# A change to a kernel

A Trainium2 kernel in Tile. Each change is traced through the code before it is run; then its result is given, and at the end why.

## The inputs

From the reference program:

~~~python
D_MODEL = 1024
BATCH = 1
SEQ = 2048
DEPTH = 1
MIX_WIDTH = D_MODEL
CONV_WIDTH = MIX_WIDTH // 2
SGU_WIDTH = MIX_WIDTH - CONV_WIDTH
HEAD_DIM = 64
CONV_HEADS = CONV_WIDTH // HEAD_DIM
SGU_HEADS = SGU_WIDTH // HEAD_DIM
CONV_K = 3
CHUNK = 128
IN_COLS = 3 * CONV_WIDTH + 2 * SGU_WIDTH
D_FF = ((8 * D_MODEL // 3 + 255) // 256) * 256
N_MOD = 6
EPS = 1e-6
kernel_name = "hybrid_shortconv_chunked_sgu_adaln"
_first_inputs = setup_inputs
_narrow_inputs = setup_inputs
_drawn_inputs = setup_inputs
def setup_inputs(seed: int = 0) -> dict:
    key = jax.random.key(seed)
    ks = jax.random.split(key, 20)
    f32 = jnp.float32
    nrm = lambda k, shape, scale: jax.random.normal(k, shape, f32) * scale
    gain = lambda k, shape: 1.0 + 0.02 * jax.random.normal(k, shape, f32)
    return {
        "x": nrm(ks[0], (BATCH, SEQ, D_MODEL), 1.0),
        "c": nrm(ks[1], (BATCH, D_MODEL), 1.0),
        "w_mod": nrm(ks[2], (DEPTH, D_MODEL, N_MOD * D_MODEL), D_MODEL ** -0.5),
        "b_mod": nrm(ks[3], (DEPTH, N_MOD * D_MODEL), 0.01),
        "norm_mix": gain(ks[4], (DEPTH, D_MODEL)),
        "w_in": nrm(ks[5], (DEPTH, D_MODEL, IN_COLS), D_MODEL ** -0.5),
        "conv_w": nrm(ks[6], (DEPTH, CONV_K, CONV_WIDTH), CONV_K ** -0.5),
        "v_norm": gain(ks[7], (DEPTH, SGU_WIDTH)),
        "w_s": nrm(ks[8], (DEPTH, SGU_HEADS, CHUNK, CHUNK), CHUNK ** -0.5),
        "b_s": gain(ks[9], (DEPTH, SGU_HEADS, CHUNK)),
        "out_norm_a": gain(ks[10], (DEPTH, CONV_WIDTH)),
        "out_norm_b": gain(ks[11], (DEPTH, SGU_WIDTH)),
        "w_out": nrm(ks[12], (DEPTH, MIX_WIDTH, D_MODEL), MIX_WIDTH ** -0.5),
        "norm_ffn": gain(ks[13], (DEPTH, D_MODEL)),
        "w_up": nrm(ks[14], (DEPTH, D_MODEL, 2 * D_FF), D_MODEL ** -0.5),
        "w_down": nrm(ks[15], (DEPTH, D_FF, D_MODEL), D_FF ** -0.5),
        "norm_final": gain(ks[16], (D_MODEL,)),
    }
def setup_inputs(seed=0):
    import zlib
    import numpy as np
    out = dict(_first_inputs(seed))
    spreads = {}
    factors = {'b_mod': 3.433,
     'norm_mix': 3.884,
     'v_norm': 8.0,
     'b_s': 8.0,
     'out_norm_a': 7.032,
     'out_norm_b': 7.067,
     'norm_ffn': 4.388,
     'norm_final': 2.906}
    for name, (base, spread) in spreads.items():
        noise = np.random.default_rng([zlib.crc32(name.encode()), seed]).standard_normal(out[name].shape)
        drawn = base * np.exp(spread * noise) if base else spread * noise
        out[name] = __import__('jax').numpy.asarray(drawn.astype(out[name].dtype))
    for name, factor in factors.items():
        out[name] = (out[name] * factor).astype(out[name].dtype)
    return out
def setup_inputs(seed=0):
    out = dict(_narrow_inputs(seed))
    wider = {'v_norm': 6.12, 'b_s': 4.27, 'out_norm_a': 3.33, 'out_norm_b': 3.36, 'norm_final': 3.24}
    for name, times in wider.items():
        mean = out[name].mean()
        out[name] = (mean + times * (out[name] - mean)).astype(out[name].dtype)
    return out
def setup_inputs(seed=0):
    import zlib
    import numpy as np
    out = dict(_drawn_inputs(seed))
    spreads = {}
    factors = {}
    for name, (base, spread) in spreads.items():
        noise = np.random.default_rng([zlib.crc32(name.encode()), seed]).standard_normal(out[name].shape)
        drawn = base * np.exp(spread * noise) if base else spread * noise
        out[name] = __import__('jax').numpy.asarray(drawn.astype(out[name].dtype))
    for name, factor in factors.items():
        out[name] = (out[name] * factor).astype(out[name].dtype)
    return out
~~~

## The kernel

This version passes the check below.

~~~python
from contextlib import ExitStack
import concourse.bass as bass
import concourse.tile as tile
from concourse import mybir
from concourse.masks import make_identity
from concourse._compat import with_exitstack
F32 = mybir.dt.float32
F32R = mybir.dt.float32r
AF = mybir.ActivationFunctionType
ALU = mybir.AluOpType
P = 128
S = 2048
D = 1024
CW = 512
FF = 2816
HD = 64
NH = 8
Q = 512
NQ = S // Q
NB = 2
QB = NQ // NB
KT = D // P
CT = CW // P
NJ = FF // P
EPS = 1e-6
HS = 0.375 ** 0.2
V_NMIX, V_NFFN, V_NFIN, V_ONA, V_ONB, V_CW, V_BMOD, V_BS = 0, 8, 16, 24, 28, 32, 44, 92
NVEC = 100
U_CONV, U_V, U_U, U_OUT, U_FF = 0, 12, 16, 20, 28
NU = U_FF + 3 * NJ
@with_exitstack
def trunk_kernel(
    ctx: ExitStack,
    tc: tile.TileContext,
    xT: bass.AP,
    crow: bass.AP,
    wpair: bass.AP,
    wmodT: bass.AP,
    vecs: bass.AP,
    vnorm: bass.AP,
    wsT: bass.AP,
    wts: bass.AP,
    outT: bass.AP,
):
    nc = tc.nc
    const = ctx.enter_context(tc.tile_pool(name="const", bufs=1))
    pool = ctx.enter_context(tc.tile_pool(name="pool", bufs=1))
    psum = ctx.enter_context(tc.tile_pool(name="psum", bufs=8, space=bass.MemoryType.PSUM))
    def ps_tile(name):
        return psum.tile([P, Q], F32, tag="ps", name=name)
    def hi_lo_tile(name):
        return pool.tile([P, 2, Q], F32R, tag="hT", name=name, bufs=16)
    def quad(tag, name, bufs, dt=F32):
        return pool.tile([P, 4, Q], dt, tag=tag, name=name, bufs=bufs)
    def tmp(name):
        return pool.tile([P, Q], F32, tag="t", name=name, bufs=6)
    cb = const.tile([P, D], F32, name="cb")
    vec = const.tile([P, NVEC], F32, name="vec")
    ones_d = const.tile([P, P], F32, name="ones_d")
    nc.vector.memset(ones_d, 1.0 / D)
    ones_c = const.tile([P, P], F32, name="ones_c")
    nc.vector.memset(ones_c, 1.0 / CW)
    eps_t = const.tile([P, 1], F32, name="eps_t")
    nc.vector.memset(eps_t, EPS * HS ** -2)
    ident = const.tile([P, P], F32, name="ident")
    make_identity(nc, ident)
    def vcol(i):
        return vec[:, i:i + 1]
    def rsqrt_into(r, ms, n):
        nc.scalar.activation(r, ms, AF.Abs_reciprocal_sqrt, bias=eps_t, scale=HS ** -2)
        y = tmp("y")[:, :n]
        a = tmp("a")[:, :n]
        nc.vector.tensor_mul(y, r, r)
        nc.vector.scalar_tensor_tensor(out=y, in0=ms, scalar=EPS, in1=y, op0=ALU.add, op1=ALU.mult)
        nc.vector.scalar_tensor_tensor(
            out=a, in0=y, scalar=-10.0 / 3.0 * HS ** 2, in1=y, op0=ALU.add, op1=ALU.mult
        )
        nc.vector.scalar_tensor_tensor(out=r, in0=a, scalar=5.0 * HS ** 4, in1=r, op0=ALU.add, op1=ALU.mult)
    def square_into(acc, src, first, add=None):
        if first:
            nc.scalar.activation(acc, src, AF.Square)
        else:
            sq = tmp("sq")[:, :src.shape[-1]]
            nc.scalar.activation(sq, src, AF.Square)
            (add or nc.vector).tensor_add(acc, acc, sq)
    def acc_tile(name):
        return pool.tile([P, Q], F32, tag="acc", name=name, bufs=3)
    def rms_rows(sums, ones, name, ms=None):
        n = sums[0].shape[-1]
        ms = (ms or ps_tile(f"ms_{name}"))[:, :n]
        for k, s in enumerate(sums):
            nc.tensor.matmul(ms, ones, s, start=k == 0, stop=k == len(sums) - 1)
        return rms_finish(ms, n, name)
    def rms_finish(ms, n, name):
        r = pool.tile([P, Q], F32, tag="R", name=f"R_{name}", bufs=2)[:, :n]
        rsqrt_into(r, ms, n)
        return r
    def split(dst, src, sub=None):
        nc.scalar.copy(dst[:, 0, :], src)
        (sub or nc.vector).tensor_sub(dst[:, 1, :], src, dst[:, 0, :].bitcast(F32))
    def weight_tile(name):
        return pool.tile([P, 2, 1024], F32R, tag="w", name=f"w_{name}", bufs=5)
    def weight(u, name, sub=None):
        raw = pool.tile([P, 1024], F32, tag="raw", name=f"raw_{name}", bufs=3)
        nc.sync.dma_start(raw, wts[u])
        w = weight_tile(name)
        split(w, raw, sub)
        return w
    def mm3(ps, l_hi, l_lo, r_hi, r_lo, start, stop):
        nc.tensor.matmul(ps, l_hi, r_hi, start=start, stop=False)
        nc.tensor.matmul(ps, l_hi, r_lo, start=False, stop=False)
        nc.tensor.matmul(ps, l_lo, r_hi, start=False, stop=stop)
    mod = const.tile([P, 48], F32, name="mod")
    gain = const.tile([P, 2, KT], F32, name="gain")
    def modulation(t, w):
        nc.vector.scalar_tensor_tensor(
            out=w, in0=w, scalar=1.0, in1=cb, op0=ALU.mult, op1=ALU.mult, accum_out=mod[:, t:t + 1]
        )
        nc.vector.tensor_add(mod[:, t:t + 1], mod[:, t:t + 1], vcol(V_BMOD + t))
    def gains(i, g0, kt):
        nc.vector.scalar_tensor_tensor(
            out=gain[:, i, kt:kt + 1], in0=mod[:, 24 * i + 8 + kt:24 * i + 9 + kt], scalar=1.0,
            in1=vcol(g0 + kt), op0=ALU.add, op1=ALU.mult,
        )
    todo = list(range(16, 48))
    def more_modulation(n):
        for _ in range(min(n, len(todo))):
            t = todo.pop(0)
            raw = pool.tile([P, 1024], F32, tag="raw", name=f"wm_{t}", bufs=3)
            nc.sync.dma_start(raw, wmodT[t - 16])
            modulation(t, raw)
            if 32 <= t < 40:
                gains(1, V_NFFN, t - 32)
    def scaled(dst, src, r, i, kt):
        nc.vector.scalar_tensor_tensor(
            out=dst, in0=src, scalar=gain[:, i, kt:kt + 1], in1=r, op0=ALU.mult, op1=ALU.mult
        )
    def shifted(u, i, kt, name):
        sh = mod[:, 24 * i + kt:24 * i + kt + 1]
        h = hi_lo_tile(f"h_{name}")
        nc.scalar.activation(h[:, 0, :], u, AF.Identity, bias=sh)
        nc.vector.scalar_tensor_tensor(
            out=h[:, 1, :], in0=u, scalar=sh, in1=h[:, 0, :].bitcast(F32), op0=ALU.add, op1=ALU.subtract
        )
        return h
    def modulated(src, r, i, kt, name):
        u = tmp(f"u_{name}")
        scaled(u, src, r, i, kt)
        return shifted(u, i, kt, name)
    def load_x_tile(q, kt):
        xt = pool.tile([P, Q], F32, tag="xin", name=f"xin_{q}_{kt}", bufs=8)
        nc.sync.dma_start(xt, xT[q, :, kt, :])
        return xt
    def load_x(q):
        return [load_x_tile(q, kt) for kt in range(KT)]
    def x_squares(q, xs, add=None):
        acc = acc_tile(f"sx_{q}")
        for kt in range(KT):
            square_into(acc, xs[kt], kt == 0, add)
        return acc
    halo = const.tile([P, CT, 2], F32, name="halo")
    nc.vector.memset(halo, 0.0)
    ws_sb = const.tile([P, NH, P], F32, name="ws_sb")
    vn_b = const.tile([P, CW], F32, name="vn_b")
    def sgu_consts():
        nc.sync.dma_start(ws_sb, wsT)
        nc.gpsimd.affine_select(
            out=ws_sb, in_=ws_sb, compare_op=ALU.is_ge, fill=0.0, base=0,
            pattern=[[0, NH], [1, P]], channel_multiplier=-1,
        )
        nc.sync.dma_start(vn_b, vnorm.partition_broadcast(P))
    def project(ps, w, hq, sl=slice(0, Q)):
        for kt in range(KT):
            ksl = slice(kt * P, kt * P + P)
            mm3(ps, w[:, 0, ksl], w[:, 1, ksl], hq[kt][:, 0, sl], hq[kt][:, 1, sl], kt == 0, kt == KT - 1)
    class Conv:
        def __init__(self, b):
            self.b = b
            self.ya = None
        def gate(self, ct, i, cg, hc, bg):
            b = self.b
            if self.ya is None:
                self.ya = [quad("x1", f"ya_{b}_{k}", 4) for k in range(QB)]
                self.acc = [acc_tile(f"sa_{b}_{k}") for k in range(QB)]
            cgs = tmp(f"cg_{b}_{ct}_{i}")
            nc.scalar.copy(cgs, cg)
            z = pool.tile([P, Q + 2], F32, tag="xin", name=f"z_{b}_{ct}_{i}", bufs=8)
            nc.vector.tensor_copy(z[:, 0:2], halo[:, ct, :])
            nc.vector.tensor_mul(z[:, 2:], hc, cgs)
            nc.vector.tensor_copy(halo[:, ct, :], z[:, Q:Q + 2])
            t = tmp(f"cv_{b}_{ct}_{i}")
            nc.scalar.mul(t, z[:, 0:Q], vcol(V_CW + ct))
            for k in (1, 2):
                nc.vector.scalar_tensor_tensor(
                    out=t, in0=z[:, k:k + Q], scalar=vcol(V_CW + 4 * k + ct), in1=t,
                    op0=ALU.mult, op1=ALU.add,
                )
            y = self.ya[i][:, ct, :]
            nc.vector.tensor_mul(y, bg, t)
            square_into(self.acc[i], y, ct == 0)
        def normalise(self, i):
            r = rms_rows([self.acc[i]], ones_c, f"a{self.b}_{i}")
            for ct in range(CT):
                nc.vector.tensor_mul(self.ya[i][:, ct, :], self.ya[i][:, ct, :], r)
        def split(self, i):
            return [scaled_split(self.ya[i][:, ct, :], vcol(V_ONA + ct), f"ya_{self.b}_{i}_{ct}")
                    for ct in range(CT)]
        def unit(self, u, sub=None):
            return weight(U_CONV + u, f"c{self.b}_{u}", sub)
        def first(self, n):
            m = n - n % 3
            return [(u, i) for us in (range(m), range(m, n)) for i in range(QB) for u in us]
        def ps(self, u, i):
            return ps_tile(f"c{self.b}_{u}_{i}")
        def rest(self, u0, pss, hT, extra):
            for u in range(u0, 3 * CT):
                w = self.unit(u)
                row = []
                for i in range(QB):
                    ps = self.ps(u, i)
                    project(ps, w, hT[i])
                    row.append(ps)
                pss.append(row)
                extra()
                if u % 3 == 2:
                    for i in range(QB):
                        self.gate(u // 3, i, *[row[i] for row in pss])
                    pss = []
    def scaled_split(src, col, name):
        h = hi_lo_tile(name)
        nc.scalar.mul(h[:, 0, :], src, col)
        nc.vector.scalar_tensor_tensor(
            out=h[:, 1, :], in0=src, scalar=col, in1=h[:, 0, :].bitcast(F32), op0=ALU.mult, op1=ALU.subtract
        )
        return h
    def token_rms(t, name):
        n = Q // P
        ms = pool.tile([P, n], F32, tag="ms", name=f"ms_{name}", bufs=2)
        for c in range(n):
            sq = tmp(f"sq_{name}")
            nc.scalar.activation(sq, t[:, c, :], AF.Square, accum_out=ms[:, c:c + 1])
        nc.vector.tensor_scalar_mul(ms, ms, 1.0 / CW)
        r = pool.tile([P, n], F32, tag="rt", name=f"rt_{name}", bufs=2)
        rsqrt_into(r, ms, n)
        return r
    def token_major(hq, ws, out, name, after=lambda c: None):
        for c in range(Q // P):
            ps = ps_tile(f"{name}_{c}")
            csl = slice(c * P, c * P + P)
            for kt in range(KT):
                h, w = hq[kt], ws[kt // 2]
                ksl = slice((kt % 2) * CW, (kt % 2) * CW + CW)
                mm3(ps, h[:, 0, csl], h[:, 1, csl], w[:, 0, ksl], w[:, 1, ksl], kt == 0, kt == KT - 1)
            nc.scalar.activation(out[:, c, :], ps, AF.Gelu_apprx_tanh)
            after(c)
    def spatial_gate(u, vn, name):
        pss = []
        for hp in range(NH // 2):
            ps = ps_tile(f"mx_{name}_{hp}").rearrange("p (h c d) -> p h c d", h=2, d=HD)
            for k in range(2):
                h = 2 * hp + k
                dsl = slice(h * HD, h * HD + HD)
                nc.tensor.matmul(ps[:, k], ws_sb[:, h, :], vn[:, :, dsl], start=True, stop=True)
            for k in range(2):
                h = 2 * hp + k
                dsl = slice(h * HD, h * HD + HD)
                nc.vector.scalar_tensor_tensor(
                    out=u[:, :, dsl], in0=ps[:, k], scalar=vcol(V_BS + h), in1=u[:, :, dsl],
                    op0=ALU.add, op1=ALU.mult,
                )
        r = token_rms(u, f"y_{name}")
        for c in range(Q // P):
            nc.vector.tensor_scalar_mul(u[:, c, :], u[:, c, :], r[:, c:c + 1])
    def channel_major(y, name):
        out = []
        for ct in range(CT):
            ps = ps_tile(f"tr_{name}_{ct}")
            for c in range(Q // P):
                csl = slice(c * P, c * P + P)
                nc.tensor.transpose(ps[:, csl], y[:, c, ct * P:ct * P + P], ident)
            out.append(scaled_split(ps, vcol(V_ONB + ct), f"yb_{name}_{ct}"))
        return out
    def mixer(b, hT, conv):
        wv = [weight(U_V + k, f"v{b}_{k}") for k in range(4)]
        vn = []
        for i in range(QB):
            v = quad("x1", f"v_{b}_{i}", 4)
            def after(c):
                if i == 0 and c in (1, 2):
                    conv.normalise(c - 1)
                if i == 0:
                    more_modulation(2)
            token_major(hT[i], wv, v, f"v{b}_{i}", after)
            r = token_rms(v, f"v{b}_{i}")
            for c in range(Q // P):
                nc.vector.scalar_tensor_tensor(
                    out=v[:, c, :], in0=v[:, c, :], scalar=r[:, c:c + 1], in1=vn_b, op0=ALU.mult, op1=ALU.mult
                )
            vn.append(v)
        more_modulation(len(todo))
        wu = [weight(U_U + k, f"u{b}_{k}") for k in range(4)]
        us = [quad("g", f"u_{b}_{i}", 3) for i in range(QB)]
        y = []
        token_major(hT[0], wu, us[0], f"u{b}_0")
        spatial_gate(us[0], vn[0], f"{b}_0")
        y.append(conv.split(0))
        def after(c):
            if c == 2:
                y[0] += channel_major(us[0], f"{b}_0")
        token_major(hT[1], wu, us[1], f"u{b}_1", after)
        spatial_gate(us[1], vn[1], f"{b}_1")
        y.append(conv.split(1))
        return y, lambda: channel_major(us[1], f"{b}_1")
    def out_proj(b, y, late):
        xq = [[quad("x1", f"x1_{b}_{i}_{k}", 4) for k in range(2)] for i in range(QB)]
        for k in range(2):
            for i in range(QB):
                nc.sync.dma_start(xq[i][k], xT[b * QB + i, :, 4 * k:4 * k + 4, :])
        nxt["xq"] = xq
        x1 = [[xq[i][dt // 4][:, dt % 4, :] for dt in range(KT)] for i in range(QB)]
        acc = [acc_tile(f"s1_{b}_{i}") for i in range(QB)]
        h2 = [[], []]
        for grp in range(2):
            ws = [weight(U_OUT + 4 * grp + k, f"o{b}_{grp}_{k}") for k in range(4)]
            for i in range(QB):
                for k in range(4):
                    dt = 4 * grp + k
                    ps = ps_tile(f"o{b}_{i}_{dt}")
                    project(ps, ws[k], y[i])
                    x = x1[i][dt]
                    nc.vector.scalar_tensor_tensor(
                        out=x, in0=ps, scalar=mod[:, 16 + dt:17 + dt], in1=x, op0=ALU.mult, op1=ALU.add
                    )
                    square_into(acc[i], x, dt == 0)
                    if (grp, i, k) == (0, 0, 1):
                        y[1] += late()
                    if (grp, i) == (1, 1):
                        if k == 0:
                            r = rms_rows([acc[0]], ones_d, f"1{b}_0")
                        for kt in ((), (0, 1, 2), (3, 4, 5), (6, 7))[k]:
                            h2[0].append(modulated(x1[0][kt], r, 1, kt, f"2_{b}_0_{kt}"))
        def second():
            r = rms_rows([acc[1]], ones_d, f"1{b}_1")
            return lambda: [modulated(x1[1][kt], r, 1, kt, f"2_{b}_1_{kt}") for kt in range(KT)]
        return x1, h2, second
    class Up:
        def __init__(self, b, j):
            self.b, self.j = b, j
            self.w = [weight(U_FF + 3 * j + k, f"gu{b}_{j}_{k}") for k in range(2)]
            self.g = quad("g", f"g_{b}_{j}", 3, F32R)
        def run(self, i, h, mid=lambda: None, sl=slice(0, Q)):
            pss = []
            for k in range(2):
                ps = ps_tile(f"gu{self.b}_{self.j}_{i}_{k}")[:, sl]
                project(ps, self.w[k], h, sl=sl)
                pss.append(ps)
                if k == 0:
                    mid()
            s = tmp(f"s_{self.b}_{self.j}_{i}")[:, sl]
            nc.scalar.activation(s, pss[0], AF.Silu)
            nc.vector.tensor_mul(s, pss[1], s)
            split(self.g[:, 2 * i:2 * i + 2, sl], s)
    class Down:
        def __init__(self, b, ups, x1):
            self.b, self.ups, self.x1 = b, ups, x1
            self.w = [weight(U_FF + 3 * u.j + 2, f"d{b}_{u.j}") for u in ups]
        def run(self, i, lead=0, after=lambda dt: None, sl=slice(0, Q)):
            n = len(self.ups)
            pss = {}
            def part(dt, k):
                if k == 0:
                    pss[dt] = ps_tile(f"d{self.b}_{self.ups[0].j}_{i}_{dt}")[:, sl]
                dsl = slice(dt * P, dt * P + P)
                w, g = self.w[k], self.ups[k].g
                mm3(pss[dt], w[:, 0, dsl], w[:, 1, dsl], g[:, 2 * i, sl], g[:, 2 * i + 1, sl],
                    k == 0, k == n - 1)
            for dt in range(lead):
                part(dt, 0)
            for dt in range(KT):
                for k in range(1 if dt < lead else 0, n):
                    part(dt, k)
                x = self.x1[i][dt][:, sl]
                nc.vector.scalar_tensor_tensor(
                    out=x, in0=pss[dt], scalar=mod[:, 40 + dt:41 + dt], in1=x, op0=ALU.mult, op1=ALU.add
                )
                after(dt)
    def final(x, dt, r):
        nc.vector.scalar_tensor_tensor(
            out=x, in0=x, scalar=vcol(V_NFIN + dt), in1=r, op0=ALU.mult, op1=ALU.mult
        )
    def store(b, i, xq, dt, n, sl=slice(0, Q)):
        d0 = dt + 1 - n
        nc.sync.dma_start(outT[b * QB + i, :, d0:dt + 1, sl], xq[i][d0 // 4][:, d0 % 4:d0 % 4 + n, sl])
    def ffn(b, x1, h2, second, early, last):
        ups = [Up(b, 0), Up(b, 1)]
        later = []
        ups[0].run(0, h2[0], mid=lambda: later.append(second()))
        h2[1] = later[0]()
        ups[1].run(0, h2[0])
        ups[0].run(1, h2[1])
        ups[1].run(1, h2[1])
        for j in range(2, NJ, 2):
            nxt = Up(b, j)
            for i in range(QB):
                nxt.run(i, h2[i])
                early(j, i)
            down = Down(b, ups, x1)
            for i in range(QB):
                down.run(i)
            ups = [nxt, Up(b, j + 1)]
            if j + 2 < NJ:
                for i in range(QB):
                    ups[1].run(i, h2[i])
        last(ups, Down(b, ups, x1))
    def start():
        n = 4
        ms = [ps_tile(f"ms_x{q}") for q in range(QB)]
        conv = Conv(0)
        pss = [[None] * QB for _ in range(n)]
        for u, i in conv.first(n):
            pss[u][i] = conv.ps(u, i)
        xs = [load_x(0), None]
        nc.sync.dma_start(cb, crow.partition_broadcast(P))
        nc.sync.dma_start(vec, vecs)
        for kt in range(KT):
            sq = tmp(f"sq0_{kt}")
            nc.scalar.activation(sq, xs[0][kt], AF.Square)
            nc.tensor.matmul(ms[0], ones_d, sq, start=kt == 0, stop=kt == KT - 1)
        nc.scalar.activation(cb, cb, AF.Silu)
        hT = [[], []]
        r = [None, None]
        ws = [weight_tile(f"c0_k{k}") for k in range(KT // 2)]
        def load(kt):
            pair = pool.tile([P, 2, D], F32, tag="x1", name=f"wp_{kt}", bufs=4)
            nc.sync.dma_start(pair, wpair[kt])
            raw = pool.tile([P, 1024], F32, tag="raw", name=f"raw_c0_k{kt}", bufs=3)[:, :n * P]
            nc.sync.dma_start(
                raw.rearrange("p (u c) -> p u c", u=n),
                wts[U_CONV:U_CONV + n, :, kt * P:kt * P + P].rearrange("u p c -> p u c"),
            )
            if kt == 2:
                xs[1] = []
                for k in range(2):
                    half = quad("g", f"x_1_{k}", 3)
                    nc.sync.dma_start(half, xT[1, :, 4 * k:4 * k + 4, :])
                    xs[1] += [half[:, t, :] for t in range(4)]
            modulation(kt, pair[:, 0, :])
            modulation(8 + kt, pair[:, 1, :])
            gains(0, V_NMIX, kt)
            split(ws[kt // 2][:, :, (kt % 2) * n * P:(kt % 2 + 1) * n * P], raw, nc.gpsimd)
        def step(i, kt):
            hT[i].append(modulated(xs[i][kt], r[i], 0, kt, f"1_{i}_{kt}"))
            h, w = hT[i][kt], ws[kt // 2]
            for u in range(n):
                o = (kt % 2 * n + u) * P
                mm3(pss[u][i], w[:, 0, o:o + P], w[:, 1, o:o + P], h[:, 0, :], h[:, 1, :],
                    kt == 0, kt == KT - 1)
        for kt in range(KT):
            load(kt)
            if kt == 0:
                r[0] = rms_finish(ms[0], Q, "x0")
            step(0, kt)
            if kt == 3:
                acc = x_squares(1, xs[1], nc.gpsimd)
            if kt == 4:
                nc.tensor.matmul(ms[1], ones_d, acc, start=True, stop=True)
                r[1] = rms_finish(ms[1], Q, "x1")
            if kt >= 5:
                step(1, 2 * (kt - 5))
                step(1, 2 * (kt - 5) + 1)
        step(1, 6)
        step(1, 7)
        sgu_consts()
        for i in range(QB):
            conv.gate(0, i, *[pss[u][i] for u in range(3)])
        conv.rest(n, pss[3:], hT, lambda: more_modulation(3))
        return hT, conv
    nxt = {}
    def early(j, i):
        q = QB
        if j + 6 == NJ and i == 0:
            xs = load_x(q)
            nxt["x"] = [xs]
            nxt["acc"] = x_squares(q, xs)
        if j + 4 == NJ and i == 0:
            r = rms_rows([nxt["acc"]], ones_d, f"x{q}")
            for kt in range(KT):
                scaled(nxt["x"][0][kt], nxt["x"][0][kt], r, 0, kt)
            nxt["h"] = [[], []]
    def transition(ups, down):
        b = 0
        x1, xq, h2, h = down.x1, nxt["xq"], nxt["h2"], nxt["h"]
        acc = [acc_tile(f"s2_{b}_{i}") for i in range(QB)]
        ups[1].run(0, h2[0])
        xs = []
        def after(dt):
            square_into(acc[0], x1[0][dt], dt == 0, nc.gpsimd)
            h[0].append(shifted(nxt["x"][0][dt], 0, dt, f"1_{QB}_{dt}"))
            xs.append(load_x_tile(QB + 1, dt))
        down.run(0, 4, after)
        ups[1].run(1, h2[1])
        sx = x_squares(QB + 1, xs, nc.gpsimd)
        r0 = rms_rows([acc[0]], ones_d, f"f{b}_0")
        conv = Conv(1)
        n = 4
        ws = [conv.unit(u, nc.gpsimd) for u in range(3)]
        r3 = []
        def after(dt):
            square_into(acc[1], x1[1][dt], dt == 0, nc.gpsimd)
            final(x1[0][dt], dt, r0)
            if dt % 4 == 3:
                store(b, 0, xq, dt, 4)
            if dt == 3:
                r3.append(rms_rows([sx], ones_d, f"x{QB + 1}"))
        down.run(1, 4, after)
        ws.append(conv.unit(3, nc.gpsimd))
        pss = [[None] * QB for _ in range(n)]
        ms = ps_tile(f"ms_f{b}_1")
        for u, i in conv.first(n):
            pss[u][i] = conv.ps(u, i)
        for i in range(QB):
            for u in range(n):
                project(pss[u][i], ws[u], h[i])
                if (i, u) == (0, 0):
                    for kt in range(KT):
                        h[1].append(modulated(xs[kt], r3[0], 0, kt, f"1_{QB + 1}_{kt}"))
                if (i, u) == (0, 2):
                    r1 = rms_rows([acc[1]], ones_d, f"f{b}_1", ms)
                    conv.gate(0, 0, *[row[0] for row in pss[:3]])
                    for dt in range(KT):
                        final(x1[1][dt], dt, r1)
                        if dt % 4 == 3:
                            store(b, 1, xq, dt, 4)
                if (i, u) == (1, 2):
                    conv.gate(0, 1, *[row[1] for row in pss[:3]])
        conv.rest(n, pss[3:], h, lambda: None)
        nxt["conv"] = conv
    def ending(ups, down):
        b = NB - 1
        x1, xq, h2 = down.x1, nxt["xq"], nxt["h2"]
        n = Q // 2
        pieces = [(0, slice(0, Q)), (1, slice(0, n)), (1, slice(n, Q))]
        for k, (i, sl) in enumerate(pieces):
            def mid():
                if k:
                    i0, sl0 = pieces[k - 1]
                    r = rms_rows(sums, ones_d, f"f{b}_{k - 1}")
                    for dt in range(KT):
                        final(x1[i0][dt][:, sl0], dt, r)
                        if dt % 4 == 3:
                            store(b, i0, xq, dt, 4, sl0)
            ups[1].run(i, h2[i], mid, sl)
            acc = acc_tile(f"s2_{b}_{k}")[:, sl]
            sums = [acc]
            def after(dt):
                x = x1[i][dt][:, sl]
                if dt < KT - 2:
                    square_into(acc, x, dt == 0, nc.gpsimd)
                else:
                    sq = tmp("sq")[:, sl]
                    nc.scalar.activation(sq, x, AF.Square)
                    sums.append(sq)
            down.run(i, 4, after, sl)
        i, sl = pieces[-1]
        r = rms_rows(sums, ones_d, f"f{b}_2")
        for dt in range(KT):
            final(x1[i][dt][:, sl], dt, r)
            if dt % 2:
                store(b, i, xq, dt, 2, sl)
    hT, conv = start()
    for b in range(NB):
        y, late = mixer(b, hT, conv)
        x1, h2, second = out_proj(b, y, late)
        nxt["h2"] = h2
        if b + 1 < NB:
            ffn(b, x1, h2, second, early, transition)
            hT, conv = nxt["h"], nxt["conv"]
        else:
            ffn(b, x1, h2, second, lambda j, i: None, ending)
def _columns(a):
    return a.reshape(-1, P).T
def _k_tiles(w):
    return w.reshape(-1, P, w.shape[1]).transpose(1, 0, 2)
def _layouts(x, c, w_mod, b_mod, norm_mix, w_in, conv_w, v_norm, w_s, b_s,
             out_norm_a, out_norm_b, w_out, norm_ffn, w_up, w_down, norm_final):
    import numpy as np
    units = []
    for ct in range(CT):
        for k in (1, 2, 0):
            o = k * CW + ct * P
            units.append(_k_tiles(w_in[0][:, o:o + P]))
    for o in (2048, 1536):
        for k in range(4):
            units.append(_k_tiles(w_in[0][2 * k * P:(2 * k + 2) * P, o:o + CW]))
    for dt in range(KT):
        units.append(_k_tiles(w_out[0][:, dt * P:dt * P + P]))
    for j in range(NJ):
        units.append(_k_tiles(w_up[0][:, j * P:j * P + P]))
        units.append(_k_tiles(w_up[0][:, FF + j * P:FF + j * P + P]))
        units.append(w_down[0][j * P:j * P + P])
    pairs = w_mod[0].T.reshape(6, KT, P, D)[:2].transpose(1, 2, 0, 3)
    vecs = np.concatenate(
        [_columns(norm_mix[0]), _columns(norm_ffn[0]), _columns(norm_final), _columns(out_norm_a[0]),
         _columns(out_norm_b[0]), _columns(conv_w[0].reshape(-1)), _columns(b_mod[0]), b_s[0].T], axis=1)
    return {
        "xT": x[0].T.reshape(KT, P, NQ, Q).transpose(2, 1, 0, 3),
        "crow": c[0],
        "wpair": pairs,
        "wmodT": w_mod[0].T.reshape(48, P, D)[16:],
        "vecs": vecs,
        "vnorm": v_norm[0],
        "wsT": w_s[0].transpose(2, 0, 1),
        "wts": np.stack([u.reshape(P, 1024) for u in units]),
    }
def kernel(**inputs):
    import numpy as np
    import concourse.bacc as bacc
    from concourse.bass_utils import run_bass_kernel_spmd
    nc = bacc.Bacc("TRN2", target_bir_lowering=False, num_devices=1, dynamic_dma_scratch_size=1024)
    arrays, args = {}, []
    for name, a in _layouts(**{k: np.asarray(v) for k, v in inputs.items()}).items():
        a = np.ascontiguousarray(a)
        arrays[f"in_{name}"] = a
        args.append(nc.dram_tensor(f"in_{name}", a.shape, mybir.dt.from_np(a.dtype), kind="ExternalInput").ap())
    out = nc.dram_tensor("outT", (NQ, P, KT, Q), F32, kind="ExternalOutput").ap()
    with tile.TileContext(nc) as tc:
        trunk_kernel(tc, *args, out)
    r = run_bass_kernel_spmd(nc, [arrays], core_ids=[0])
    got = r.results[0]["outT"]
    return np.ascontiguousarray(got.transpose(0, 3, 2, 1)).reshape(1, S, D)
~~~

## The check

Each version is built for the chip and then run in the instruction-level simulator with its race detector on. The run must end, and the outputs must be finite and agree with the reference within bounds. A version can fail by a data race, a semaphore race, a deadlock, NaN or inf, wrong values, a read of memory that it has not written, or a refusal by the build. The simulator fills memory that was never written with NaN and refuses most reads of bytes that still belong to an earlier tile. Tile gives a tile its slot at its first write; tiles of one tag take their slots in the order in which the code first writes them, while other ready work may be reordered; a deadlock over slots is found when the kernel is built.

## Change 1, to the kernel above

~~~diff
--- before.py
+++ after.py
@@ -98,8 +98,9 @@
     def split(dst, src, sub=None):
         nc.scalar.copy(dst[:, 0, :], src)
         (sub or nc.vector).tensor_sub(dst[:, 1, :], src, dst[:, 0, :].bitcast(F32))
-    def weight_tile(name):
-        return pool.tile([P, 2, 1024], F32R, tag="w", name=f"w_{name}", bufs=5)
+    def weight_tile(name, other=False):
+        tag, bufs = ("g", 3) if other else ("w", 5)
+        return pool.tile([P, 2, 1024], F32R, tag=tag, name=f"w_{name}", bufs=bufs)
     def weight(u, name, sub=None):
         raw = pool.tile([P, 1024], F32, tag="raw", name=f"raw_{name}", bufs=3)
         nc.sync.dma_start(raw, wts[u])
@@ -177,6 +178,7 @@
         def __init__(self, b):
             self.b = b
             self.ya = None
+            self.begun = set()
         def gate(self, ct, i, cg, hc, bg):
             b = self.b
             if self.ya is None:
@@ -197,7 +199,8 @@
                 )
             y = self.ya[i][:, ct, :]
             nc.vector.tensor_mul(y, bg, t)
-            square_into(self.acc[i], y, ct == 0)
+            square_into(self.acc[i], y, i not in self.begun)
+            self.begun.add(i)
         def normalise(self, i):
             r = rms_rows([self.acc[i]], ones_c, f"a{self.b}_{i}")
             for ct in range(CT):
@@ -413,68 +416,79 @@
                     ups[1].run(i, h2[i])
         last(ups, Down(b, ups, x1))
     def start():
-        n = 4
-        ms = [ps_tile(f"ms_x{q}") for q in range(QB)]
+        n = 8
+        c_sb = pool.tile([P, 1024], F32, tag="raw", name="c_sb", bufs=3)[:1, :]
+        nc.sync.dma_start(c_sb, crow)
+        xs = load_x(0)
+        nc.sync.dma_start(vec, vecs)
+        for k in range(2):
+            ps = ps_tile(f"c_{k}")
+            nc.tensor.matmul(ps, ones_d[:1, :], c_sb[:, k * Q:k * Q + Q], start=True, stop=True)
+            nc.scalar.activation(cb[:, k * Q:k * Q + Q], ps, AF.Silu, scale=float(D))
+        ms = ps_tile("ms_x0")
         conv = Conv(0)
-        pss = [[None] * QB for _ in range(n)]
-        for u, i in conv.first(n):
-            pss[u][i] = conv.ps(u, i)
-        xs = [load_x(0), None]
-        nc.sync.dma_start(cb, crow.partition_broadcast(P))
-        nc.sync.dma_start(vec, vecs)
+        pss = [conv.ps(u, 0) for u in range(n)]
+        acc = acc_tile("sx_0")
         for kt in range(KT):
-            sq = tmp(f"sq0_{kt}")
-            nc.scalar.activation(sq, xs[0][kt], AF.Square)
-            nc.tensor.matmul(ms[0], ones_d, sq, start=kt == 0, stop=kt == KT - 1)
-        nc.scalar.activation(cb, cb, AF.Silu)
-        hT = [[], []]
-        r = [None, None]
-        ws = [weight_tile(f"c0_k{k}") for k in range(KT // 2)]
-        def load(kt):
+            if kt < KT // 2:
+                sq = tmp(f"sq0_{kt}")
+                nc.scalar.activation(sq, xs[kt], AF.Square)
+                nc.tensor.matmul(ms, ones_d, sq, start=kt == 0, stop=False)
+            else:
+                square_into(acc, xs[kt], kt == KT // 2)
+        nc.tensor.matmul(ms, ones_d, acc, start=False, stop=True)
+        h0 = []
+        for kt in range(KT):
             pair = pool.tile([P, 2, D], F32, tag="x1", name=f"wp_{kt}", bufs=4)
             nc.sync.dma_start(pair, wpair[kt])
-            raw = pool.tile([P, 1024], F32, tag="raw", name=f"raw_c0_k{kt}", bufs=3)[:, :n * P]
+            raw = pool.tile([P, 1024], F32, tag="raw", name=f"raw_c0_k{kt}", bufs=3)
             nc.sync.dma_start(
                 raw.rearrange("p (u c) -> p u c", u=n),
                 wts[U_CONV:U_CONV + n, :, kt * P:kt * P + P].rearrange("u p c -> p u c"),
             )
-            if kt == 2:
-                xs[1] = []
-                for k in range(2):
-                    half = quad("g", f"x_1_{k}", 3)
-                    nc.sync.dma_start(half, xT[1, :, 4 * k:4 * k + 4, :])
-                    xs[1] += [half[:, t, :] for t in range(4)]
             modulation(kt, pair[:, 0, :])
             modulation(8 + kt, pair[:, 1, :])
             gains(0, V_NMIX, kt)
-            split(ws[kt // 2][:, :, (kt % 2) * n * P:(kt % 2 + 1) * n * P], raw, nc.gpsimd)
-        def step(i, kt):
-            hT[i].append(modulated(xs[i][kt], r[i], 0, kt, f"1_{i}_{kt}"))
-            h, w = hT[i][kt], ws[kt // 2]
+            w = weight_tile(f"c0_k{kt}", kt >= 5)
+            split(w, raw, nc.gpsimd)
+            if kt == 0:
+                r = rms_finish(ms, Q, "x0")
+            h = modulated(xs[kt], r, 0, kt, f"1_0_{kt}")
+            h0.append(h)
             for u in range(n):
-                o = (kt % 2 * n + u) * P
-                mm3(pss[u][i], w[:, 0, o:o + P], w[:, 1, o:o + P], h[:, 0, :], h[:, 1, :],
-                    kt == 0, kt == KT - 1)
-        for kt in range(KT):
-            load(kt)
-            if kt == 0:
-                r[0] = rms_finish(ms[0], Q, "x0")
-            step(0, kt)
-            if kt == 3:
-                acc = x_squares(1, xs[1], nc.gpsimd)
-            if kt == 4:
-                nc.tensor.matmul(ms[1], ones_d, acc, start=True, stop=True)
-                r[1] = rms_finish(ms[1], Q, "x1")
-            if kt >= 5:
-                step(1, 2 * (kt - 5))
-                step(1, 2 * (kt - 5) + 1)
-        step(1, 6)
-        step(1, 7)
+                sl = slice(u * P, u * P + P)
+                mm3(pss[u], w[:, 0, sl], w[:, 1, sl], h[:, 0, :], h[:, 1, :], kt == 0, kt == KT - 1)
+        xs = []
+        for k in range(2):
+            half = quad("x1", f"x_1_{k}", 4)
+            nc.sync.dma_start(half, xT[1, :, 4 * k:4 * k + 4, :])
+            xs += [half[:, t, :] for t in range(4)]
+        acc = x_squares(1, xs)
+        row = {(u, 0): ps for u, ps in enumerate(pss)}
+        ws = {}
+        def unit(u, i, h):
+            if u not in ws:
+                ws[u] = conv.unit(u)
+            row[u, i] = conv.ps(u, i)
+            project(row[u, i], ws[u], h)
+        def gate(ct, i):
+            conv.gate(ct, i, *[row[3 * ct + k, i] for k in range(3)])
+        gate(0, 0)
+        gate(1, 0)
+        unit(8, 0, h0)
+        r = rms_rows([acc], ones_d, "x1")
+        h1 = [modulated(xs[kt], r, 0, kt, f"1_1_{kt}") for kt in range(KT)]
+        gate(2, 0)
         sgu_consts()
-        for i in range(QB):
-            conv.gate(0, i, *[pss[u][i] for u in range(3)])
-        conv.rest(n, pss[3:], hT, lambda: more_modulation(3))
-        return hT, conv
+        for u in (9, 10, 11):
+            unit(u, 0, h0)
+        gate(3, 0)
+        for u in (9, 10, 11, 8, 6, 7, 0, 1, 2, 3, 4, 5):
+            unit(u, 1, h1)
+            more_modulation(3)
+            if u in (11, 7, 2, 5):
+                gate(u // 3, 1)
+        return [h0, h1], conv
     nxt = {}
     def early(j, i):
         q = QB
~~~

### Trace

1. The hunks in order.
 - `weight_tile`: an `other` flag moves a tile from tag `w` (5 slots) to tag `g` (3 slots).
 - `Conv`: a `begun` set decides when `self.acc[i]` is overwritten instead of added to.
 - `start`, head: `n = 8`; `c_sb` is one row of a `raw` tile; `cb` comes from two K=1 matmuls and Silu; there is one `ms`, eight `pss`, and `acc` for x tiles 4 to 7.
 - `start`, loop: chunk 0 only, weight tiles of eight units, the last three under `g`.
 - `start`, tail: chunk 1 is loaded into two `x1` quads, and units and gates run in a new order through `row` and `ws`.

2. Tag `g` bytes. `[P, 2, 1024]` F32R takes 2·1024·4 = 8192 bytes a partition, and the `quad` on `g` takes 4·512·4 = 8192. No slot grows. `raw`, `x1`, `w`, `xin` and `acc` also keep their sizes and counts, so no space sum is needed.

3. `cb`. The DMA writes partition 0 of `c_sb`, 1024 floats. The matmul takes `ones_d[:1, :]` as [1,128] and `c_sb[:, k*Q:k*Q+Q]` as [1,512], so only partition 0 is read and the 127 unwritten rows are never touched. The output is [128,512] fp32, one bank. Each value is c/1024, a power-of-two scaling, and `scale=float(D)` restores c before Silu. The scale is applied before the function, as the Trainium skill's ScalarE page on activation LUTs states. Both halves of `cb` are written before `modulation(0, ...)` reads it.

4. Is `nc.sync.dma_start(c_sb, crow)` a legal pairing? `c_sb` is [1,1024] while `crow` is `c[0]`, shape (1024,). The element counts agree and only a unit dimension differs. Whether the builder demands equal rank is not shown by the kernel, and the Trainium skill does not say. This remains a small uncertainty about the build; the bytes addressed are right.

5. The mean square of x chunk 0. For kt = 0..3, `start=kt == 0, stop=False` adds the squares. For kt = 4, `square_into(acc, xs[4], True)` overwrites, and 5..7 add. The last matmul uses `start=False, stop=True`. The bank holds this group only, so another group's start cannot clear its bits. The sum covers all eight tiles at 1/1024.

6. PSUM slots, 8 in all. First writes run c_0, c_1, ms_x0, then pss[0] to pss[7]. The first three fill slots 0..2 and pss[0..4] fill 3..7. pss[5] and pss[6] take the slots of c_0 and c_1, released by Silu. pss[7] takes that of ms, whose last reads are in `rms_finish`. Could that be a cycle? `rms_finish` needs only squares and matmuls already issued, and pss[0] itself needs `h`, which needs `r`. The order closes it.

7. The tail in PSUM. In code order, `gate(0, 0)` and `gate(1, 0)` free six tiles before unit 8 and ms_x1 are written. In code order, with 6, 7, 8 and ms_x1, at most four are live. `gate(2, 0)` frees three. In the second loop each ct collects three tiles: 9,10,11; then 8,6,7; then 0,1,2; then 3,4,5. The gates at u = 11, 7, 2, 5 name ct 3, 2, 0, 1. At u = 7 all of 6, 7, 8 exist for i = 1.

8. Weight layout. `raw` viewed as (u c) with u = 8, c = 128 receives `wts[0:8, :, kt*P:...]`, so columns u·128.. hold unit u's k-tile kt. The matmul slice `u * P` matches. For kt = 0: start true; kt = 4: neither; kt = 7: stop true. Each of the eight groups has its own bank.

9. Tag `w`: c0_k0..k4 occupy five slots, and k5, k6, k7 take `g`. Units 8, 9, 10, 11 then take the slots of k0..k3 after their matmuls. All four must live until the i = 1 loop, whose uses run 9, 10, 11, 8. Unit 6 takes k4's slot, making five live names. Unit 7 needs a freed one: even the oldest, unit 8, is read by `unit(8, 1, h1)` earlier than the first write of 7. Units 0..5 follow likewise. No instruction waits on a later one.

10. Tag `x1`, 4 slots: wp_0..wp_7 rotate; x_1_0 and x_1_1 follow wp_4 and wp_5; ya_0_0 and ya_0_1 follow wp_6 and wp_7. The later `v` quads take the x_1 slots, which are free once `h1` is computed, before the mixer. ya_0_1 is first written only at `gate(3, 1)`, still ahead of `v`. Tag `acc`, 3 slots: sx_0, sx_1, sa_0_0, then sa_0_1 on sx_0's slot, whose matmul is done. `sgu_consts` touches const tiles only.

11. Does `gate` with i = 1 starting at ct 3 break the accumulator or halo? At `gate(3, 1)`, 1 is not in `begun`, so Square writes `acc[1]` before it is read; ct 2, 0, 1 add. For i = 0 the order is 0..3. In `transition` the first gate of each i is ct 0, the same meaning as before. `halo[:, ct, :]` is per ct, and every `gate(ct, 0)` precedes `gate(ct, 1)`, so the carried columns are chunk 0's last two.

12. Tag `hT`, 16 slots: h0 fills 8, h1 fills 8. In the mixer, `conv.split(0)` and the c == 2 `channel_major` need eight, exactly those of h0, whose last use is `token_major(hT[0], wu, ...)`, earlier. `conv.split(1)` comes after h1's last use. Tag `xin`: `z` tiles reuse x tiles of chunk 0, all read by then. Tag `g` afterwards: `us` quads follow k5..k7, long finished.

13. Modulation. `todo` holds 32 entries; twelve calls of 3 pop all 32, with `min` guarding the last ones. Columns 16..47 of `mod` and `gains(1, ...)` are complete earlier than before. `gate` operands: `tensor_mul(z, hc, cgs)` and `tensor_mul(y, bg, t)` have one PSUM input each, within the rule of the Trainium skill's PSUM page. GpSimd's new `split` operands are SBUF only.

14. Weighing: slots, groups, halo and accumulators close. The riskiest new access is the reuse of five `w` slots while 8..11 stay live, closed by the order `(9, 10, 11, 8, 6, 7, ...)`. The one open point is the rank difference in the `crow` DMA, judged unlikely to be refused. The forecast is a pass.

Verdict before the run: it passes the check (chance of passing: 84 in 100).

### Result

The version passed the check.

## Why change 1 passed

A near version deadlocked:

~~~text
DeadlockException: Deadlock detected!
Tile z_0_0_0_522 (needed by I-523, InstTensorCopy from kernel.py::190) is waiting for a slot of tag 'xin' of pool 'pool' (bufs=8); all of that tag's slots are held by xin_1_0_477, xin_1_1_479, xin_1_2_481, xin_1_3_483, xin_1_4_485, xin_1_5_487, xin_1_6_489, xin_1_7_491.
Tile ms_x1_576 (needed by I-577, InstMatmult from kernel.py::92) is waiting for a slot of tag 'ps' of pool 'psum' (bufs=8); all of that tag's slots are held by c0_1_0_110, c0_2_0_111, c0_3_0_112, c0_4_0_113, c0_5_0_114, c0_6_0_115, c0_7_0_116, c0_8_0_551.
[cut]
~~~

From that version to this one:

~~~diff
--- before.py
+++ after.py
@@ -459,5 +459,9 @@
                 sl = slice(u * P, u * P + P)
                 mm3(pss[u], w[:, 0, sl], w[:, 1, sl], h[:, 0, :], h[:, 1, :], kt == 0, kt == KT - 1)
-        xs = load_x(1)
+        xs = []
+        for k in range(2):
+            half = quad("x1", f"x_1_{k}", 4)
+            nc.sync.dma_start(half, xT[1, :, 4 * k:4 * k + 4, :])
+            xs += [half[:, t, :] for t in range(4)]
         acc = x_squares(1, xs)
         row = {(u, 0): ps for u, ps in enumerate(pss)}
~~~

The easiest break was between tags `xin` and `ps` in the tail of `start`. `gate(0, 0)` writes a `z` tile of tag `xin` (8 slots), and only after that do the readers of `hc` and `bg` free their banks.

The near version's `load_x(1)` first wrote eight `xin_1_*` tiles, which filled the tag. Those tiles are released by `modulated(xs[kt], r, ...)`, which needs `r` from `rms_rows([acc], ones_d, "x1")`, hence a `ps` slot for `ms_x1`. The message shows all eight `ps` slots held by `c0_1` to `c0_8`. `c0_0` had gone after `nc.scalar.copy(cgs, cg)`, and `c0_8` took its slot. `c0_1` and `c0_2` wait for `z_0_0_0`, which waits for `xin`. The circle closes.

Here `half = quad("x1", f"x_1_{k}", 4)` keeps chunk 1 out of `xin`. Chunk 0's eight x tiles are released by the main loop, so `z` gets a slot, the gates free banks, and `ms_x1` follows. The two quads follow `wp_4` and `wp_5` on `x1`, while `ya_0_0` and `ya_0_1` follow `wp_6` and `wp_7`, so four slots suffice.

The deciding rule is slots at first write, with one tag's tiles in code order: a stated rule of the check, and the message shows its effect.

On a chip. No chip run of this version is shown, and a pass in the simulator leaves that open.

The trace in hindsight. The forecast was right. Steps 7, 10 and 12 decided it: the gates free banks ahead of `ms_x1`, `x_1_0` and `x_1_1` fit in `x1`, and "`z` tiles reuse x tiles of chunk 0, all read by then". The trace never joined them into the `xin` and `ps` circle.

Step 9, "making five live names", stands as a bound: in code order the last reads of 9, 10, 11 and 8 come before unit 6, but k4's slot is free by then, so the writes of unit 6 can be scheduled while those four still hold their slots. Step 14 ranks the risk wrongly: the `w` slots close as step 9 says, and the riskiest place was `xin` with `ps`.

The pass settles step 4's doubt: the build accepts `nc.sync.dma_start(c_sb, crow)`.

To carry over. When a change fills all PSUM slots and moves a load ahead of the gates that free them, follow every SBUF tag those gates write first. Check that the slots of that tag are not all held by tiles that can be released only through a further PSUM tile.
